# A change to a kernel

A Trainium2 kernel in Tile. Each change is traced through the code before it is run; then its result is given, and at the end why.

## The inputs

From the reference program:

~~~python
D_MODEL = 2048
BATCH = 1
SEQ = 512
DEPTH = 1
DEC_BATCH = 8
DEC_SEQ = 1
PAST_LEN = 4096
PAGE_SIZE = 128
HEAD_DIM = 64
N_HEADS = D_MODEL // HEAD_DIM
N_ATT_HEADS = N_HEADS // 2
N_RWKV_HEADS = N_HEADS - N_ATT_HEADS
D_ATT = N_ATT_HEADS * HEAD_DIM
D_RWKV = N_RWKV_HEADS * HEAD_DIM
QKV_COLS = 3 * D_ATT + 3 * D_RWKV
BRANCHES = ((128, 1), (512, 4), (2048, 16))
W_MAX = max(w for w, _ in BRANCHES)
BAND = 128
NUM_BUCKETS = 32
MAX_DISTANCE = W_MAX
ATT_SCALE = HEAD_DIM ** -0.5
D_FF = -(-8 * D_MODEL // (3 * 256)) * 256
D_DECAY_LORA = 64
D_AAA_LORA = 64
D_MV_LORA = 32
D_GATE_LORA = 160
RMS_EPS = 1e-6
GN_EPS = 64e-5
kernel_name = 'hymba_dilated_attn_rwkv7_adaln_step'
~~~

The reference program's inputs, by name, type and shape:

~~~text
x_prompt: float32 [1, 512, 2048]
x_sample: float32 [8, 1, 2048]
c_prompt: float32 [1, 2048]
c_sample: float32 [8, 2048]
cache_k: float32 [1, 8, 2048, 16, 64]
cache_v: float32 [1, 8, 2048, 16, 64]
state_wkv: float32 [1, 8, 16, 64, 64]
state_shift: float32 [1, 8, 2048]
rel_bias: float32 [32, 16]
ada_w: float32 [1, 2048, 12288]
ada_b: float32 [1, 12288]
norm1_g: float32 [1, 2048]
norm2_g: float32 [1, 2048]
w_in: float32 [1, 2048, 6144]
q_norm_g: float32 [1, 64]
k_norm_g: float32 [1, 64]
mu_wag: float32 [1, 3, 2048]
mu_rkv: float32 [1, 3, 1024]
decay_w0: float32 [1, 1024]
decay_w1: float32 [1, 2048, 64]
decay_w2: float32 [1, 64, 1024]
aaa_a0: float32 [1, 1024]
aaa_w1: float32 [1, 2048, 64]
aaa_w2: float32 [1, 64, 1024]
gate_w1: float32 [1, 2048, 160]
gate_w2: float32 [1, 160, 1024]
vres_mu: float32 [0, 2048]
vres_v0: float32 [0, 1024]
vres_w1: float32 [0, 2048, 32]
vres_w2: float32 [0, 32, 1024]
k_k: float32 [1, 1024]
k_a: float32 [1, 1024]
r_k: float32 [1, 16, 64]
lnx_g: float32 [1, 1024]
lnx_b: float32 [1, 1024]
w_out: float32 [1, 2048, 2048]
w_gu: float32 [1, 2048, 11264]
w_down: float32 [1, 5632, 2048]
~~~

## The kernel

This version passes the check below. Parts that the changes do not touch are left out, as marked.

~~~python
import math
import numpy as np
import concourse.bass as bass
import concourse.tile as tile
from concourse import mybir
F32 = mybir.dt.float32
F32R = mybir.dt.float32r
I32 = mybir.dt.int32
AF = mybir.ActivationFunctionType
ALU = mybir.AluOpType
AX = mybir.AxisListType
PSUM = bass.MemoryType.PSUM
DRAM = bass.MemoryType.DRAM
P = 128
D = 2048
KT = D // P
SEQ = 512
NB = 8
TOK = SEQ + NB
TOKS = TOK + NB
HT = TOK // 2
HS = TOKS // 2
NH = 16
NPR = 8
E = 64
DFF = 5632
FT = DFF // P
DRW = 1024
W_CACHE = 2048
NPOS = 321
POS = ((128, 1920, 1), (96, 1536, 4), (96, 0, 16))
C1 = -0.5 * math.exp(-0.5)
NEG = -1.0e30
RMS_EPS = 1e-6
GN_EPS = 64e-5
def _bucket(d):
    if d < 16:
        return d
    return min(31, 16 + int(math.log(d / 16) / math.log(2048 / 16) * 16))
def _mult(d):
    return int(d <= 128) + int(d % 4 == 0 and d <= 512) + int(d % 16 == 0 and d <= 2048)
def constants():
# ... lines 43 to 49 left out
    c[:, 384:512] = np.tile(np.concatenate([lt, le], 1), (2, 1))
    c[:, 512:640] = np.tile(np.concatenate([le, lt], 1), (2, 1))
    c[:, 640:768] = (np.arange(128) % 64) != 0
    m1 = (s // 32 == t // 32) & (s // 16 % 2 == 0) & (t // 16 % 2 == 1)
    c[:, 768:832] = np.tile(m1, (2, 1))
# ... lines 55 to 66 left out
def hymba_step(tc, a):
    nc = tc.nc
    ve, ac, gp, pe, sp = nc.vector, nc.scalar, nc.gpsimd, nc.tensor, nc.sync
# ... lines 70 to 74 left out
    def mm(out, lhsT, rhs, start=True, stop=True):
        pe.matmul(out, lhsT=lhsT, rhs=rhs, start=start, stop=stop)
# ... lines 77 to 79 left out
    def strassen(mkpool, sfx, ht, NX=8, RAW=2, HL=3, PC=2, PT=1, S4="ps", placed=None):
# ... lines 81 to 83 left out
        def psf(name, tag="ps"):
            return (psG if tag == "ps" else psF).tile([P, 512], F32, tag=tag, name=name, bufs=1)
        def pair_tile(name, tag="pc"):
            return (pt_ if tag == "pt" else tp).tile([P, 2, 2 * ht], F32, tag=tag, name=name, bufs=dict(pc=PC, pt=PT).get(tag, 1))
        def act_blocks(t, name):
            if placed:
                i = turn_[0] % NX
                x = xp[i].tile([P, 2, 7, ht], F32R, tag=f"x{i}", name=f"x7_{name}", bufs=1)
                turn_[0] += 1
            else:
                x = xp.tile([P, 2, 7, ht], F32R, tag="x7", name=f"x7_{name}", bufs=NX)
# ... lines 95 to 105 left out
        def columns(src):
            def load(raw, k, name):
                sp.dma_start(raw.rearrange("p (k m) c -> p k (m c)", k=2), src[k * P : (k + 2) * P, :].rearrange("(k p) m -> p k m", p=P))
            return load
        def product(load, kpairs, xs, name, hook=None):
            M = {m: psf(f"{name}{m}", m) for m in order}
            last = len(xs) - 1
            for i0 in range(0, len(xs), 2):
                nb = min(2, len(xs) - i0)
                tw = wf.tile([P, 2, 8, P], F32, tag="raw", name=f"{name}w{i0}", bufs=RAW)[:, :nb]
# ... lines 116 to 120 left out
                for j in range(nb):
                    i, x = i0 + j, xs[i0 + j]
                    w = wf.tile([P, 2, 7, P], F32R, tag="hl", name=f"{name}hl{i}", bufs=HL)
# ... lines 124 to 147 left out
    with ExitStack() as top:
        def pools(stack):
            return lambda name, bufs=1, **kw: stack.enter_context(tc.tile_pool(reuse_waits="tile", name=name, bufs=bufs, **kw))
        LEFT, RIGHT = "left", "right"
# ... lines 152 to 156 left out
        ident = cp.tile([P, P], F32, name="ident")
        ac.dma_start(ident, a["cst"][:, 0:128])
        bd = ep.tile([P, P], F32, name="bd")
        ac.dma_start(bd, a["cst"][:, 256:384])
        sel4 = ep.tile([P, 32], F32, name="sel4")
        ve.tensor_reduce(sel4, ident.rearrange("p (g e) -> p e g", g=4), axis=AX.X, op=ALU.add)
        def tr(out, in_, n=P):
            pe.transpose(out, in_=in_, identity=ident[:n, 0:n])
        def rsqrt(y, t, x):
            ve.tensor_scalar(y.bitcast(I32), x.bitcast(I32), 1, None, op0=ALU.logical_shift_right)
            ve.tensor_scalar(y.bitcast(I32), y.bitcast(I32), -1, 1597463007, op0=ALU.mult, op1=ALU.add)
            for _ in range(3):
                ve.tensor_mul(t, y, y)
                ve.scalar_tensor_tensor(t, in0=t, scalar=-0.5, in1=x, op0=ALU.mult, op1=ALU.mult)
                ve.scalar_tensor_tensor(y, in0=t, scalar=1.5, in1=y, op0=ALU.add, op1=ALU.mult)
        modT = cp.tile([P, 64, 9], F32, name="modT")
        modS = []
        vT = ep.tile([P, 256], F32, name="vT")
        n2g = cp.tile([P, KT], F32, name="n2g")
        adab = ep.tile([P, 96], F32, name="adab")
# ... lines 177 to 181 left out
        omr = ep.tile([P, 24], F32, name="omr")
        nkk = ep.tile([P, 8], F32, name="nkk")
        oka = ep.tile([P, 8], F32, name="oka")
        A1 = cp.tile([P, KT, 9], F32, name="A1")
        xsT = cp.tile([P, KT, NB], F32, name="xsT")
        mixs = cp.tile([P, KT, NB], F32, name="mixs")
        gs = ep.tile([P, NPR, NB], F32, name="gs")
        rnq = ep.tile([P, NPR, 4, 2], F32, name="rnq")
        ppl = ep.tile([P, NPR, 8], F32, name="ppl")
        c_st = ep.tile([P, KT, 32], F32, name="c_st")
        ones = cp.tile([P, P], F32, name="ones")
        def ada_steps(blk, raws, ptile, copy, split=8, per=1):
# ... lines 194 to 212 left out
        def ada_side(blk, split=KT):
            fill_raw = lambda name, k=0: wf.tile([P, 4, P], F32, tag="raw", name=f"raw_{name}", bufs=NRAW).rearrange("p a b -> p (a b)")
            return ada_steps(blk, fill_raw, psf, fill_raw, split)
        def step(gens):
            while gens:
                try:
                    next(gens[0])
                    return
                except StopIteration:
                    gens.pop(0)
        NRAW, NRAWF, NLW, NRA = 5, 5, 3, 2
        AQ = sp
        pha = mid.enter_context(ExitStack())
        tp, wf, xp, psF, psf, pair_tile, act_blocks, columns, product, combine = strassen(lambda name, **kw: pools(pha)(name, **{"side": RIGHT, **kw}), "a", HS, PC=3)
        pp_ = pools(pha)("par")
        omw = pp_.tile([P, 48], F32, name="omw")
        w0h = pp_.tile([P, 8], F32, name="w0h")
        a0h = pp_.tile([P, 8], F32, name="a0h")
        smp = pp_.tile([P, NPR, 5, NB], F32, name="smp")
        gqk = pp_.tile([P, 2], F32, name="gqk")
# ... lines 233 to 236 left out
        lacc = [la.tile([P, 2, 2 * HS], F32, name=f"lacc{g}") for g in range(2)]
        def lora_part(g, q, n):
            def load(raw, k, name):
                w = la.tile([P, 2, P], F32, tag="lw", name=f"lw_{name}", bufs=NLW)
# ... lines 241 to 252 left out
            M = product(load, kp_h[k2], x7[k2], f"l{g}_{q}")
# ... lines 254 to 257 left out
        with tc.tile_pool(reuse_waits="tile", name="start", bufs=1) as st:
            rows128 = lambda ap: bass.AP(tensor=ap.tensor, offset=0, ap=[[P, int(np.prod(ap.shape)) // P], [1, P]])
            modS.append(st.tile([P, 32, 9], F32, name="modS"))
            crow = st.tile([P, 2, P], F32, name="crow")
            sp.dma_start(crow[:, 0, :], rows128(a["c_sample"]))
            sp.dma_start(crow[:KT, 1, :], rows128(a["c_prompt"]))
            vrows = st.tile([P, 2, P], F32, name="vrows")
# ... lines 265 to 272 left out
            srow = st.tile([P, 2, P], F32, name="srow")
# ... lines 274 to 278 left out
            thc = st.tile([P, 9, KT], F32, name="thc")
# ... lines 280 to 285 left out
            XK = ((0, 7), (7, 14), (14, 16))
            xts = [xp.tile([P, 14 * HS], F32, tag="x7", name=f"xb{i}", bufs=8) for i in range(3)]
            spare = xts[2][:, 8 * P : 28 * P].rearrange("p (n c) -> p n c", c=4 * P)
            turn = [0]
            def raws(name, g):
                turn[0] += 1
                i = turn[0] % (5 + NRA)
                if i < 5:
                    return spare[:, i]
                return st.tile([P, 512], F32, tag="rawa", name=f"raw_{name}", bufs=NRA)
            def copies(name):
                return st.tile([P, 512], F32, tag="adac", name=f"raw_{name}", bufs=1)
            started = {}
            def ada(blk):
                g = started.pop(blk, None) or ada_steps(blk, raws, psf, copies)
                return next(g, None), started.setdefault(blk, g)
            ada(4)
            xbs = []
            ssq = st.tile([P, 6, 4], F32, name="ssq")
# ... lines 305 to 324 left out
            xsn = st.tile([P, KT, NB], F32, name="xsn")
            shT = st.tile([P, KT, NB], F32, name="shT")
            xsq = st.tile([P, P], F32, name="xsq")
            rs8 = st.tile([P, 3, NB], F32, name="rs8")
# ... lines 329 to 340 left out
            nsh = st.tile([P, KT + NB * KT], F32, name="nsh")
            hs4 = st.tile([P, KT, 2 * NB], F32, name="hs4")
            ve.tensor_copy(hs4[:, :, NB:], shT)
            def x_pair(k):
                i, xb = next((i, x) for i, x in enumerate(xbs) if XK[i][0] <= k < XK[i][1])
                t = pair_tile(f"h{k}", "pc")
                for j in range(2):
                    kk = k + j
                    i, xb = next((i, x) for i, x in enumerate(xbs) if XK[i][0] <= kk < XK[i][1])
                    pt = psf(f"px{kk}", ("M4", "M5", "M3", "M7")[kk % 4])
                    for b in range(4):
                        tr(pt[:, b * 128 : (b + 1) * 128], xb[:, b, (kk - XK[i][0]) * P : (kk - XK[i][0] + 1) * P])
                    ac.copy(t[:, j, :SEQ], pt)
                return t
# ... lines 355 to 379 left out
            nso = st.tile([P, 2, P], F32, name="nso")
# ... lines 381 to 393 left out
        mixd = [dr.tile([2, P, SEQ], F32, name=f"mixd{i}") for i in range(NPR)]
        wsd = dr.tile([5, NB, DRW], F32, name="wsd")
        BLK = E * E + E
        nds = [dr.tile([16, BLK], F32, name=f"nd{i}") for i in range(2)]
        xds = [dr.tile([2, 16, BLK], F32, name=f"xd{i}") for i in range(2)]
        lsd = dr.tile([NPR, 3, P, TOK], F32, name="lsd")
        sqd = dr.tile([3, NPR, NB, P], F32, name="sqd")
        prd = dr.tile([3, NPR, P, SEQ], F32, name="prd")
        rvd = dr.tile([NPR, P, SEQ], F32, name="rvd")
        abd = dr.tile([2, NPR, P, 2 * SEQ], F32, name="abd")
        bvd = dr.tile([NPR, P, SEQ], F32, name="bvd")
        pqd = dr.tile([3, NPR, P, SEQ], F32, name="pqd")
        tabd = dr.tile([NH, 640], F32, name="tabd")
        skew = dr.tile([NH, P, 640], F32, name="skew")
        hb = (slice(0, 64), slice(64, 128))
        OT, OR, OX = ve, ve, ve
        DQ, DB, DN = sp, ac, sp
        NW2 = 2
        NBIG, ADA, ADB, SD, SE, SF = 4, 8, 24, 2, 4, 2
        with tc.tile_pool(reuse_waits="tile", name="lora", bufs=1) as lp:
            def lt(name, n=TOK):
                return pair_tile(name)[:, 0, :n]
# ... lines 416 to 420 left out
            zdt = lambda name: lp.tile([P, TOK], F32R, name=name)
# ... lines 422 to 440 left out
            wst = wf.tile([P, 2, 8, P], F32, tag="raw", name="w32", bufs=2).rearrange("p x a c -> p (x a) c")
# ... lines 442 to 444 left out
            for i in range(2):
                k8 = slice(8 * i, 8 * i + 8)
                wm = wst[:, 4 + 4 * i : 8 + 4 * i].rearrange("p a (k m e) -> p (a k) m e", m=2, e=32)
                w4 = wf.tile([P, 2, 7, P], F32R, tag="hl", name=f"w4{i}", bufs=3).rearrange("p x a e -> p (x a) e")[:, :8]
# ... lines 449 to 454 left out
            sel = tp.tile([P, HS], F32, tag="m1", name="sel", bufs=1)[:, :192].rearrange("p (m i e) -> p m i e", m=2, i=3)
# ... lines 456 to 484 left out
            def w2_tile(name, srcs):
                raw = la.tile([P, 2, P], F32, tag="lw", name=f"w2r{name}", bufs=NLW).rearrange("p a b -> p (a b)")
                hi, lo = (lp.tile([P, 2 * P], F32R, tag=f"w2{x}", name=f"w2{x}{name}", bufs=NW2) for x in "hl")
                row = 0
                for x in srcs:
                    sp.dma_start(raw[row : row + x.shape[0]], x)
                    row += x.shape[0]
                ac.copy(hi[:row], raw[:row])
                return raw, hi, lo
# ... lines 494 to 536 left out
        with tc.tile_pool(reuse_waits="tile", name="pre", bufs=1) as ip:
            smask = ip.tile([P, P], F32, name="smask")
            ac.dma_start(smask, a["cst"][:, 640:768])
            big = lambda name: ip.tile([P, SEQ], F32, tag="big", name=name, bufs=NBIG)
            hf_ = lambda tag, name, w=256: ip.tile([P, w], F32, tag=tag, name=name, bufs=1)
# ... lines 542 to 563 left out
            def rwkv_pre(pr, hf):
# ... lines 565 to 583 left out
                rq = ip.tile([P, 4], F32, tag="prq", name=f"rq{pr}{hf}", bufs=2)
# ... lines 585 to 591 left out
                AR, BK = hf_("pAR", f"pAR{pr}{hf}", 512), hf_("pBK", f"pBK{pr}{hf}", 512)
# ... lines 593 to 613 left out
            def attn_in(q, j, c):
                pr0 = 2 * q
                if j < 2:
# ... lines 617 to 626 left out
                    st_ = ip.tile([P, 3, 2, 5, 2], F32, tag="ast", name=f"ast{q}{j}", bufs=2)
# ... lines 628 to 638 left out
                smq = ip.tile([NB, 256], F32, tag="smq", name=f"smq{q}{j}", bufs=1)
# ... lines 640 to 673 left out
            def sample_in():
                for p in range(0, NPR, 4):
                    pw = psf(f"pw{p}")
                    for i in range(4):
                        tr(pw[:40, i * P : (i + 1) * P], smp[:, p + i].rearrange("p s b -> p (s b)"))
                    smt = big(f"smt{p}")[:40]
                    ve.tensor_copy(smt, pw[:40])
                    DQ.dma_start(wsd[:, :, p * P : (p + 4) * P].rearrange("s b c -> (s b) c"), smt)
                    yield
            def bias_table():
                oh = pair_tile("oh", "ps").rearrange("p a t -> p (a t)")[:33, :640]
                DQ.dma_start(oh, a["oh"][:, :640])
                rb = ip.tile([33, NH], F32, name="rb0")
# ... lines 687 to 697 left out
            def side():
                count[0] += 1
                step(urgent)
                if count[0] % SD == 0:
                    step(lazy or idle)
# ... lines 703 to 716 left out
        with ExitStack() as wk_stack:
# ... lines 718 to 722 left out
            NPS, NPA, NPT, NPG, SP, SPL, PER = 1, 2, 2, 1, 1, 8, 4
            NAR, NGM, NDB, NX2, NAG, NMT = 4, 6, 5, 1, 2, 1
            R1, R2, R3, NI, NXI, NBT = 1, 0, 0, 2, 1, 2
            NTA, NTB, NTC, NZ, NL, NKV, NRA = 6, 5, 5, 6, 2, 3, 2
            psC = wk_stack.enter_context(tc.tile_pool(reuse_waits="tile", name="psC", bufs=1, space=PSUM, side=RIGHT))
            psB = wk_stack.enter_context(tc.tile_pool(reuse_waits="tile", name="psB", bufs=1, space=PSUM))
            ps = lambda name: psC.tile([P, 512], F32, tag="ps", name=name, bufs=NPS)
            psa = lambda name: psB.tile([P, 512], F32, tag="psa", name=name, bufs=NPA)
            pst = lambda name: psB.tile([P, 512], F32, tag="pst", name=name, bufs=NPT)
            pss_ = lambda name: psB.tile([P, 512], F32, tag="pss", name=name, bufs=1)
            pa = lambda name: psB.tile([P, 512], F32, tag="pa", name=name, bufs=NPG)
            psd_ = lambda name: psB.tile([P, 512], F32, tag="psd", name=name, bufs=1)
            psf_, psz, LT = pss_, ps, 0
            def tl(tag, bufs, w=TOKS, wk=wk):
                return lambda name, n=w: wk.tile([P, w], F32, tag=tag, name=name, bufs=bufs)[:, :n]
# ... lines 738 to 740 left out
            tsq, tao = tl("sq", 2, 256), tl("ao", 2, SEQ)
            tar, tbk, dg, dkv, dd = tl("ar", NAR, 1024, wl), tl("bk", 2, 1024, wi), tl("gm", NGM, 1024, wl), tl("kv", NKV, 1024), tl("db", NDB, 1024, wl)
            dbk = tl("dbk", NBT, 1024, wl) if R3 else dd
            ti = tl("i16", NI, 512, wi) if R1 else tb
# ... lines 745 to 749 left out
            def sm(name, shape, bufs=2, tag=None):
                return wk.tile(shape, F32, tag=tag or name, name=name, bufs=bufs)
            cst = wi.tile([P, 576], F32, name="cst")
            ac.dma_start(cst[:, :256], a["cst"][:, 384:640])
            ac.dma_start(cst[:, 256:], a["cst"][:, 768:])
            perm = wx.tile([P, P], F32, name="perm")
            ac.dma_start(perm, a["cst"][:, 128:256])
            gmask = cst[:, :256].rearrange("p (a b) -> p a b", a=2)
            m1 = cst[:, 256:320]
            eye16 = cst[:, 320:576]
            ohs = wk.tile([33, NPOS], F32, name="ohs")
            rbx = wk.tile([33, NPR, NB, 2], F32, name="rbx")
# ... lines 762 to 764 left out
            DB.dma_start(rb[:32, :], a["rel_bias"])
            ve.tensor_copy(rbx, rb.rearrange("p (r h) -> p r h", h=2).unsqueeze(2).to_broadcast([33, NPR, NB, 2]))
            todo = []
            raws = lambda name, g: wk.tile([P, PER, 512], F32, tag="rawa", name=f"raw_{name}", bufs=NRA)
            copies = lambda name: wk.tile([P, 512], F32, tag="adac", name=name, bufs=1)
            todo += [ada_steps(b, raws, psd_, copies, SPL, PER) for b in range(ADA, ADB)]
            def fill(n=1):
                for _ in range(n):
                    step(todo)
            late = []
            OK, OE, OA, OB, OW, OG = gp, gp, gp, gp, ve, ve
            eye2 = wi.tile([P, E], F32, name="eye2")
            ve.tensor_add(eye2, ident[:, 0:64], ident[:, 64:128])
            Sall = [wl.tile([P, 9, P], F32, name=f"Sall{i}") for i in range(2)]
            for x in Sall:
                gp.memset(x, 0.0)
            def rwkv_pair(pr):
                AR, BK, bv = tar(f"AR{pr}"), tbk(f"BK{pr}"), tbv(f"bv{pr}")
                sp.dma_start(BK, abd[1, pr])
                sp.dma_start(AR, abd[0, pr])
                ARv = AR.rearrange("p (b s t) -> p b s t", s=4, t=E)
                UV = dd(f"UV{pr}").rearrange("p (c h e) -> p c h e", h=2, e=E)
                UVf = UV.rearrange("p (b c) h e -> p b c (h e)", c=2)
                vsrc = rvd[pr].rearrange("p (b e) -> p b e", b=4)
                sp.dma_start(UVf[64:, :, 0, :], vsrc[:64])
                sp.dma_start(UVf[:64, :, 1, :], vsrc[64:])
                sp.dma_start(bv, bvd[pr])
                GM = [dg(f"GM{pr}{i}").rearrange("p (c b h t) -> p c b h t", b=2, c=2, h=2) for i in range(2)]
                for i in range(2):
                    for h in range(2):
                        rows = slice(h * 64, h * 64 + 64)
                        pg = pa(f"pg{pr}{i}{h}").rearrange("p (b c t) -> p c b t", b=2, c=2)
                        for b in range(2):
                            for c in range(2):
                                cc = slice((4 * i + 2 * b + c) * 128, (4 * i + 2 * b + c + 1) * 128)
                                mm(pg[:, c, b, :], BK[rows, cc], AR[rows, cc])
                        ve.tensor_tensor(GM[i][:, :, :, h], pg, gmask.unsqueeze(2).to_broadcast([P, 2, 2, P]), op=ALU.mult)
                def gm(b, c, h, rows, cols):
                    return GM[b // 2][rows, c, b % 2, h, cols]
                nd, xd = nds[pr % 2], xds[pr % 2]
                for c in range(2):
                    for i in range(2):
                        DN.dma_start(nd[c * 8 + 4 * i : c * 8 + 4 * i + 4, : E * E].rearrange("i (s t) -> s i t", t=E),
                                     GM[i].rearrange("p c b h t -> p c (b h) t")[hb[c], c, :, hb[c]])
                dap = lambda ap, x, o, dims: bass.AP(tensor=ap.tensor, offset=ap.offset + x * 16 * BLK + o, ap=dims)
                i16 = ti(f"i16{pr}", 512)[:64]
# ... lines 811 to 813 left out
                XI = xi.rearrange("p (x e) -> p x e", x=2)
                X = XI[:, 0, :].rearrange("p (s t) -> p s t", t=16)
# ... lines 816 to 819 left out
                for s in range(6, -1, -1):
                    n = 7 - s
                    tv = tmp[:, : 128].rearrange("p (m e) -> p m e", m=2)[:, :, : n * n].rearrange("p m (t s) -> p m t s", t=n)
                    ve.tensor_tensor(tv, I8[:, :, s, s + 1 : 8].unsqueeze(2).to_broadcast([64, 2, n, n]),
                                     X8[:, :, s + 1 : 8, s + 1 : 8].rearrange("p m s t -> p m t s"), op=ALU.mult)
                    ve.tensor_reduce(X8[:, :, s, s + 1 : 8], tv, axis=AX.X, op=ALU.add)
                t3 = tmp.rearrange("p (s t k) -> p s t k", s=8, t=8)
                sh8 = [64, 8, 8, 8]
                ve.tensor_tensor(t3, I16[:, 0:8, 8:16].unsqueeze(2).to_broadcast(sh8),
                                 X[:, 8:16, 8:16].rearrange("p k t -> p t k").unsqueeze(1).to_broadcast(sh8), op=ALU.mult)
                ex = XI[:, 1, 0:64].rearrange("p (s t) -> p s t", t=8)
                ve.tensor_reduce(ex, t3, axis=AX.X, op=ALU.add)
                ve.tensor_tensor(t3, X[:, 0:8, 0:8].unsqueeze(2).to_broadcast(sh8),
                                 ex.rearrange("p k t -> p t k").unsqueeze(1).to_broadcast(sh8), op=ALU.mult)
                ve.tensor_reduce(X[:, 0:8, 8:16], t3, axis=AX.X, op=ALU.add)
                ve.tensor_copy(XI[:, 1, :].rearrange("p (t s) -> p t s", s=16), X.rearrange("p s t -> p t s"))
                XX = [txx(f"XX{pr}{x}", 512).rearrange("p (i t) -> p i t", t=E) for x in range(2)]
                for x in range(2):
                    DN.dma_start(dap(xd, x, 0, [[16 * E + 16, 64], [E, 16], [1, 16]]), XI[:, x, :].rearrange("p (s t) -> p s t", t=16))
                for x in range(2):
                    for c in range(2):
                        DN.dma_start(XX[x][hb[c]], xd[x, c * 8 : c * 8 + 8, : E * E].rearrange("i (s t) -> s i t", t=E))
                E1 = tb(f"E1{pr}", 512).rearrange("p (b h t) -> p b h t", b=4, h=2)
                for c in range(2):
                    for i in range(2):
                        OE.tensor_tensor(E1[hb[c], 2 * i : 2 * i + 2], GM[i][hb[c], c, :, :, hb[c]],
                                         m1[hb[c]].unsqueeze(1).unsqueeze(1).to_broadcast([64, 2, 2, E]), op=ALU.mult)
                E1f = E1.rearrange("p b h t -> p (b h) t")
                pq = psa(f"pq{pr}").rearrange("p (i t) -> p i t", t=E)
                for c in range(2):
                    for i in range(8):
                        mm(pq[hb[c], i, :], E1f[hb[c], i, :], XX[1][hb[c], i, :])
                Q = tb(f"Q{pr}", 512).rearrange("p (i t) -> p i t", t=E)
                ac.copy(Q, pq)
                px = psa(f"px{pr}").rearrange("p (i t) -> p i t", t=E)
                pxt = psa(f"pxt{pr}").rearrange("p (i t) -> p i t", t=E)
                for c in range(2):
                    for i in range(8):
                        mm(px[hb[c], i, :], Q[hb[c], i, :], XX[0][hb[c], i, :])
                        mm(pxt[hb[c], i, :], XX[0][hb[c], i, :], Q[hb[c], i, :])
                X2 = wi.tile([P, 512], F32, tag="x2", name=f"X2{pr}", bufs=NX2).rearrange("p (i t) -> p i t", t=E)
                X2T = tb(f"X2T{pr}", 512).rearrange("p (i t) -> p i t", t=E)
                ve.tensor_add(X2, XX[0], px)
                ve.tensor_add(X2T, XX[1], pxt)
                pq2 = psa(f"pq2{pr}").rearrange("p (i t) -> p i t", i=8)
                for c in range(2):
                    top_, bot = slice(c * 64, c * 64 + 32), slice(c * 64 + 32, c * 64 + 64)
                    for i in range(8):
                        mm(pq2[bot, i, :32], gm(i // 2, c, i % 2, top_, slice(c * 64 + 32, c * 64 + 64)), X2T[top_, i, :32])
                Q2 = tq2(f"Q2{pr}", 256).rearrange("p (i t) -> p i t", i=8)
                px2 = psa(f"px2{pr}").rearrange("p (i t) -> p i t", i=8)
                for c in range(2):
                    top_, bot = slice(c * 64, c * 64 + 32), slice(c * 64 + 32, c * 64 + 64)
                    ac.copy(Q2[bot], pq2[bot, :, :32])
                    for i in range(8):
                        mm(px2[top_, i, :32], Q2[bot, i, :], X2[bot, i, 32:])
                    ve.tensor_copy(X2[top_, :, 32:], px2[top_, :, :32])
                BKt = dbk(f"BKt{pr}").rearrange("p (c e) -> p c e", c=8)
                for q in range(2):
                    pbk = psa(f"pbk{pr}{q}")
                    for c in range(4):
                        tr(pbk[:, c * 128 : (c + 1) * 128], BK[:, (4 * q + c) * 128 : (4 * q + c + 1) * 128])
                    ac.copy(BKt[:, 4 * q : 4 * q + 4, :], pbk.rearrange("p (c e) -> p c e", c=4))
                AG = wi.tile([P, 8, 2, E], F32, tag="ag", name=f"AG{pr}", bufs=NAG)
                pat = psa(f"pat{pr}")
                for c in range(2):
                    for b in range(4):
                        mm(pat[hb[c], b * 128 : (b + 1) * 128], ARv[:, b, 3 * c, :], ident)
                ac.copy(AG[:, :, 1, :], pat.rearrange("p (i e) -> p i e", e=E))
                pgv = psa(f"pgv{pr}")
                for c in range(2):
                    for i in range(8):
                        mm(pgv[hb[c], i * 64 : i * 64 + 64], gm(i // 2, c, i % 2, hb[1 - c], hb[c]), UV[hb[1 - c], i // 2 * 2 + c, i % 2, :])
                ac.copy(AG[:, :, 0, :], pgv.rearrange("p (i e) -> p i e", e=E))
                XA = txa(f"XA{pr}", 512).rearrange("p (b h e) -> p b h e", b=4, h=2)
                for q in range(2):
                    pu = psa(f"pu{pr}{q}").rearrange("p (b h x e) -> p b h x e", b=2, h=2, x=2)
                    for c in range(2):
                        for i in range(4):
                            mm(pu[hb[c], i // 2, i % 2], X2[hb[c], 4 * q + i, :], AG[hb[c], 4 * q + i])
                    for c in range(2):
                        ac.copy(UV[hb[c], 4 * q + c : 4 * q + 4 : 2], pu[hb[c], :, :, 0, :])
                    ac.copy(XA[:, 2 * q : 2 * q + 2], pu[:, :, :, 1, :])
                Mt = wl.tile([P, 4, 2, E], F32, tag="mt", name=f"Mt{pr}", bufs=NMT)
                for c in range(2):
                    pxa = psa(f"pxa{pr}{c}")
                    for i in range(8):
                        o_ = i // 2 * 64
                        mm(pxa[hb[i % 2], o_ : o_ + 64], AG[hb[c], i, 1, :], X2[hb[c], i, :])
                    for i in range(8):
                        b, h = i // 2, i % 2
                        o_ = 256 + b * 64
                        mm(pxa[hb[h], o_ : o_ + 64], XA[hb[c], b, h, :], BKt[hb[c], 2 * b + c, h * 64 : h * 64 + 64])
                    ac.copy(ARv[:, :, 3 * c, :], pxa[:, :256].rearrange("p (b t) -> p b t", b=4))
                    ve.tensor_tensor(Mt[:, :, c, :], pxa[:, 256:].rearrange("p (b t) -> p b t", b=4),
                                     eye2.unsqueeze(1).to_broadcast([P, 4, E]), op=ALU.add)
                return lambda: chain(pr, AR, Mt, UV, BKt, GM, gm, bv)
            def chain(pr, AR, Mt, UV, BKt, GM, gm, bv):
                S = Sall[pr % 2]
# ... lines 919 to 921 left out
                for ch in range(8):
                    for h in range(2):
                        mm(pc_[hb[h], ch, :], BKt[:, ch, h * 64 : h * 64 + 64], UV[:, ch, h, :], start=True, stop=(ch == 0))
                    if ch:
                        for h in range(2):
                            mm(pc_[hb[h], ch, :], Mt[hb[h], ch // 2, ch % 2, :], S[hb[h], ch, hb[h]], start=False, stop=True)
                    for h in range(2):
                        ac.activation(S[hb[h], ch + 1, hb[h]], pc_[hb[h], ch, :], AF.Copy, scale=ppl[hb[h], pr, ch : ch + 1])
                if LT == 1 and late:
                    late.pop()()
                Y = tcn(f"Y{pr}", 512).rearrange("p (b e) -> p b e", b=4)
                for q in range(2):
                    zy = psz(f"zy{pr}{q}").rearrange("p (c e) -> p c e", c=4)
                    for c in range(4):
                        if q or c:
                            mm(zy[:, c, :], AR[:, (4 * q + c) * 128 : (4 * q + c + 1) * 128], S[:, 4 * q + c, :])
                    for c in range(2):
                        n0 = 2 if q == 0 and c == 0 else 0
                        u = UV[hb[c], 4 * q + c + n0 : 4 * q + 4 : 2].rearrange("p b h e -> p b (h e)")
                        ve.tensor_add(u, u, zy[hb[c], c + n0 :: 2, :])
                    q2 = slice(2 * q, 2 * q + 2)
                    if q == 0:
                        gp.memset(Y[64:, 0], 0.0)
                    for c in range(2):
                        n0 = 1 if q == 0 and c == 0 else 0
                        ac.copy(Y[hb[1 - c], 2 * q + n0 : 2 * q + 2], zy[hb[1 - c], c + 2 * n0 :: 2, :])
                    z2 = psz(f"z2{pr}{q}").rearrange("p (b e) -> p b e", b=4)
                    for c in range(4):
                        b, R_ = 2 * q + c // 2, hb[1 - c % 2]
                        for h in range(2):
                            mm(z2[R_, c // 2, h * 64 : h * 64 + 64], gm(b, c % 2, h, slice(0, 128), R_), UV[:, 4 * q + c, h, :])
                    ve.tensor_add(Y[:, q2], Y[:, q2], z2[:, :2])
                if LT == 2 and late:
                    late.pop()()
                def finish():
                    pf = psf_(f"pf{pr}")
                    for h in range(2):
                        mm(pf[:64, h * 64 : h * 64 + 64], S[:, 8, hb[h]], ident[:, hb[h]])
                    so = wx.tile([64, P], F32, tag="so", name=f"so{pr}", bufs=1)
                    ve.tensor_copy(so, pf[:64, :128])
# ... lines 962 to 964 left out
                    st_ = wx.tile([P, 3, 8], F32, tag="gst", name=f"gst{pr}", bufs=2)
                    ve.tensor_reduce(st_[:, 0, :], Yg, axis=AX.X, op=ALU.add)
                    ve.tensor_scalar(st_[:, 0, :], st_[:, 0, :], 1.0 / E, None, op0=ALU.mult)
                    OG.tensor_tensor(Yg, Yg, st_[:, 0, :].unsqueeze(2).to_broadcast([P, 8, E]), op=ALU.subtract)
                    y2 = tcn(f"y2{pr}", 512).rearrange("p (i e) -> p i e", e=E)
                    ac.activation(y2, Yg, AF.Square)
                    ve.tensor_reduce(st_[:, 0, :], y2, axis=AX.X, op=ALU.add)
                    ve.tensor_scalar(st_[:, 0, :], st_[:, 0, :], 1.0 / E, GN_EPS, op0=ALU.mult, op1=ALU.add)
                    rsqrt(st_[:, 1, :], st_[:, 2, :], st_[:, 0, :])
                    OG.tensor_tensor(Yg, Yg, st_[:, 1, :].unsqueeze(2).to_broadcast([P, 8, E]), op=ALU.mult)
                    gg = tcn(f"gg{pr}", SEQ)
                    sp.dma_start(gg, lsd[pr, 2, :, :SEQ])
# ... lines 977 to 985 left out
            def rwkv_sample():
                T5 = tt("T5", 320).rearrange("p (j e) -> p j e", j=5)
                sp.dma_start(T5, wsd.rearrange("s b (h e) -> (b h) s e", e=E))
                ph = tt("ph", 320).rearrange("p (j e) -> p j e", j=5)
                for j, n in enumerate(("k_k", "k_a", "r_k", "lnx_g", "lnx_b")):
                    DB.dma_start(ph[:, j, :], bass.AP(tensor=a[n].tensor, offset=0, ap=[[0, NB], [E, NH], [1, E]]))
                r, k, v, w, aa = (T5[:, j, :] for j in range(5))
# ... lines 993 to 1009 left out
                for q in range(4):
                    qi = slice(16 * q, 16 * q + 16)
                    S = dkv(f"S{q}").rearrange("p (i j) -> p i j", j=E)
                    tm = dkv(f"tm{q}").rearrange("p (i j) -> p i j", j=E)
                    sa = sm("sa", [P, 16])
                    sp.dma_start(S, Sv[:, qi, :])
                    bj = lambda x: x.unsqueeze(1).to_broadcast([P, 16, E])
                    bi = lambda x: x.unsqueeze(2).to_broadcast([P, 16, E])
                    ve.tensor_tensor(tm, S, bj(a1), op=ALU.mult)
                    ve.tensor_reduce(sa, tm, axis=AX.X, op=ALU.add)
                    ve.tensor_tensor(S, S, bj(w), op=ALU.mult)
                    ve.tensor_tensor(tm, bi(sa), bj(b0), op=ALU.mult)
                    ve.tensor_tensor(S, S, tm, op=ALU.add)
                    gp.tensor_tensor(tm, bi(v[:, qi]), bj(kp), op=ALU.mult)
                    ve.tensor_tensor(S, S, tm, op=ALU.add)
                    DB.dma_start(So[:, qi, :], S)
                    ve.tensor_tensor(tm, S, bj(r), op=ALU.mult)
                    ve.tensor_reduce(y[:, qi], tm, axis=AX.X, op=ALU.add)
                ve.tensor_reduce(ss[:, 3:4], y, axis=AX.X, op=ALU.add)
                ve.tensor_scalar(ss[:, 3:4], ss[:, 3:4], 1.0 / E, None, op0=ALU.mult)
# ... lines 1030 to 1041 left out
                for h in range(2):
                    rows = slice(h * 64, h * 64 + 64)
                    ve.tensor_mul(mixs[rows, NPR:, :], pyv[rows, h], gs[rows])
            kc = a["cache_k"][0].rearrange("b w h e -> w b (h e)")
            vc = a["cache_v"][0].rearrange("b w h e -> w b (h e)")
            def attn_pair(pr):
                c0 = pr * P
                q, kn, vt_ = (tqk(f"{n}{pr}") for n in ("aq", "ak", "av"))
                for j, x in enumerate((q, kn, vt_)):
                    sp.dma_start(x, pqd[j, pr])
                vt_ = vt_.rearrange("p (b e) -> p b e", b=4)
                rn = rnq[:, pr]
                at = tao(f"at{pr}", SEQ)
                Ts = []
                for h in range(2):
                    T = wk.tile([P, 512], F32, tag="T", name=f"T{pr}{h}", bufs=2)
                    sp.dma_start(T, bass.AP(tensor=skew.tensor, offset=skew[2 * pr + h].offset + 127, ap=[[639, P], [1, 512]]))
                    Ts.append(T)
                zs, zts = {}, {}
                def scores(qi):
                    nk = 128 * (qi + 1)
                    for h in range(2):
                        hr = slice(h * 64, h * 64 + 64)
                        pz = pst(f"pz{pr}{h}{qi}")
                        mm(pz[:, :nk], q[hr, qi * 128 : (qi + 1) * 128], kn[hr, :nk])
                        z = tz(f"z{pr}{h}{qi}", nk)
                        ve.scalar_tensor_tensor(z, in0=pz[:, :nk], scalar=rn[:, qi, h : h + 1], in1=Ts[h][:, 384 - 128 * qi :],
                                                op0=ALU.mult, op1=ALU.add)
                        mx = sm("mx", [P, 3], 4)
                        ve.tensor_reduce(mx[:, 0:1], z, axis=AX.X, op=ALU.max, negate=True)
                        ac.activation(z, z, AF.Exp, bias=mx[:, 0:1], accum_out=mx[:, 1:2])
                        ve.reciprocal(mx[:, 2:3], mx[:, 1:2])
                        ac.activation(z, z, AF.Copy, scale=mx[:, 2:3])
                        zs[qi, h] = z
                def values(qi):
                    nk = 128 * (qi + 1)
                    for h in range(2):
                        pzt = pst(f"pzt{pr}{h}{qi}")
                        for j in range(qi + 1):
                            tr(pzt[:, j * 128 : (j + 1) * 128], zs[qi, h][:, j * 128 : (j + 1) * 128])
                        zt = tz(f"zt{pr}{h}{qi}", nk)
                        ac.copy(zt, pzt[:, :nk])
                        zts[qi, h] = zt
                    po = pst(f"po{pr}{qi}")
                    for h in range(2):
                        hr = slice(h * 64, h * 64 + 64)
                        for j in range(qi + 1):
                            mm(po[hr, :128], vt_[:, j, hr], zts[qi, h][:, j * 128 : (j + 1) * 128], start=(j == 0), stop=(j == qi))
                    ve.tensor_copy(at[:, qi * 128 : (qi + 1) * 128], po[:, :128])
                scores(0)
                scores(1)
# ... lines 1093 to 1100 left out
                DB.dma_start(qb, bass.AP(tensor=sqd.tensor, offset=sqd[0, pr].offset, ap=[[0, P], [1, 1024]]))
                def rows(src, j, i, name):
                    n, row0, step = POS[i]
                    t = dkv(name)
                    tv = t.rearrange("p (b e) -> p b e", b=NB)
                    sp.dma_start(tv[:n], src[row0 : row0 + (n - 1) * step + 1 : step, :, c0 : c0 + P])
                    if i == 2:
                        sp.dma_start(t[n : n + 1, :], sqd[j, pr].rearrange("b e -> (b e)").unsqueeze(0))
                        n += 1
                    return t, n
                lg = sm("lg", [P, 3, 16], 1)
                pz = pss_(f"pzs{pr}")
                o0 = 0
                for i in range(3):
                    K, n = rows(kc, 1, i, f"K{pr}{i}")
                    OK.tensor_mul(K[:n], K[:n], qb[:n])
                    ve.tensor_reduce(lg[:n, i, :], K[:n].rearrange("p (g e) -> p g e", e=E), axis=AX.X, op=ALU.add)
                    mm(pz[:16, o0 : o0 + n], lg[:n, i, :], ident[:n, 0:n], start=True, stop=False)
                    mm(pz[:16, o0 : o0 + n], rbx[:, pr].rearrange("p b h -> p (b h)"), ohs[:, o0 : o0 + n], start=False, stop=True)
                    o0 += n
                mx = sm("mxs", [16, 3], 1)
                z = tz(f"zs{pr}", NPOS)[:16]
                ve.tensor_reduce(mx[:, 0:1], pz[:16, :NPOS], axis=AX.X, op=ALU.max, negate=True)
                ac.activation(z, pz[:16, :NPOS], AF.Exp, bias=mx[:, 0:1], accum_out=mx[:, 1:2])
                ve.reciprocal(mx[:, 2:3], mx[:, 1:2])
                ve.tensor_scalar(z, z, mx[:, 2:3], None, op0=ALU.mult)
# ... lines 1127 to 1129 left out
                o0 = 0
                for i, n in enumerate((128, 96, 97)):
                    tr(pzt[:n, i * 16 : i * 16 + 16], z[:, o0 : o0 + n], 16)
                    ac.copy(pt_[:n, i, :16], pzt[:n, i * 16 : i * 16 + 16])
                    o0 += n
                pov = pss_(f"pov{pr}")
                for i in range(3):
                    V, n = rows(vc, 2, i, f"V{pr}{i}")
                    for j in range(4):
                        mm(pov[32 * j : 32 * j + 32, :256], pt_[:n, i, :], V[:n, j * 256 : j * 256 + 256],
# ... lines 1140 to 1149 left out
            HC, HR, HA, HF, HS_ = 3000, 0, 0, 0, 0
            def at_priority(n, f, *args):
                if not n:
                    return f(*args)
                with tc.high_priority(offset=n):
                    return f(*args)
            chains = [None] * NPR
            SEQ_ = "f2 r0 r1 c0 a0 f3 r2 c1 S a1 f3 r3 c2 a2 f3 r4 c3 a3 f3 r5 c4 a4 f3 r6 c5 a5 f3 r7 c6 a6 f3 c7 L a7 f3 f99"
# ... lines 1158 to 1174 left out
        tp, wf, xp, psF, psf, pair_tile, act_blocks, columns, product, combine = strassen(
            pool, "f", HT, placed=(wts_, xpool, tmp_, sB, pt_), PT=2, S4="pt")
        NRAW = NRAWF
        count = [0]
        rest = [[ada_side(b) for b in range(ADB, 20)], [ada_side(b, SF) for b in range(max(ADB, 20), 24)]]
        def fill_f(i):
            def hook():
                count[0] += 1
                if count[0] % SE == 0:
                    step(rest[i])
            return hook
        y = yp.tile([P, KT, TOK], F32, name="y")
# ... lines 1187 to 1193 left out
        ssum = sB.tile([P, TOK], F32, name="ssum")
        for u in range(KT // 2):
            M = product(columns(w_out[:, u * 256 : (u + 1) * 256]), kp_o, xs, f"o{u}", hook=fill_f(0))
# ... lines 1197 to 1222 left out
        po = psF.tile([P, 512], F32, tag="M1", name="n2", bufs=1)
# ... lines 1224 to 1226 left out
        rt = sB.tile([P, 3, 5], F32, name="rt")
# ... lines 1228 to 1233 left out
        rs2 = [psF.tile([P, 512], F32, tag=order[1 + i], name=f"rs2{i}", bufs=1) for i in range(2)]
# ... lines 1235 to 1254 left out
        actd = [dr.tile([P, 2, TOK], F32, name=f"actd{u}") for u in range(FT // 2)]
# ... lines 1256 to 1264 left out
        YD = 2
# ... lines 1266 to 1295 left out
        for i in range(4):
            pt = psF.tile([P, 512], F32, tag=order[i], name=f"pys{i}", bufs=1)
# ... lines 1298 to 1302 left out
_INS = ["x_prompt", "x_sample", "c_prompt", "c_sample", "cache_k", "cache_v", "state_wkv", "state_shift", "rel_bias",
# ... lines 1304 to 1306 left out
_OUTS = [("y_prompt", (1, 512, 2048)), ("y_sample", (8, 1, 2048)),
# ... lines 1308 to 1311 left out
def kernel(**inputs):
# ... lines 1313 to 1317 left out
    for name, x in [(n, inputs[n]) for n in _INS] + [("cst", cst), ("oh", oh)]:
        x = np.ascontiguousarray(x)
        arrays[f"in_{name}"] = x
        args[name] = nc.dram_tensor(f"in_{name}", x.shape, mybir.dt.from_np(x.dtype), kind="ExternalInput").ap()
    for name, shape in _OUTS:
        args[name] = nc.dram_tensor(f"out_{name}", shape, F32, kind="ExternalOutput").ap()
# ... lines 1324 to 1328 left out
~~~

## The check

Each version is built for the chip and then run in the instruction-level simulator with its race detector on. The run must end, and the outputs must be finite and agree with the reference within bounds. A version can fail by a data race, a semaphore race, a deadlock, NaN or inf, wrong values, a read of memory that it has not written, or a refusal by the build. The simulator fills memory that was never written with NaN and refuses most reads of bytes that still belong to an earlier tile. Tile gives a tile its slot at its first write; tiles of one tag take their slots in the order in which the code first writes them, while other ready work may be reordered; a deadlock over slots is found when the kernel is built.

## Change 1, to the kernel above

~~~diff
--- before.py
+++ after.py
@@ -791,14 +791,14 @@
                 sp.dma_start(bv, bvd[pr])
                 GM = [dg(f"GM{pr}{i}").rearrange("p (c b h t) -> p c b h t", b=2, c=2, h=2) for i in range(2)]
                 for i in range(2):
+                    pg = [f(f"pg{pr}{i}{h}").rearrange("p (b c t) -> p c b t", b=2, c=2) for h, f in enumerate((pa, psa))]
+                    for b in range(2):
+                        for c in range(2):
+                            cc = slice((4 * i + 2 * b + c) * 128, (4 * i + 2 * b + c + 1) * 128)
+                            for h in range(2):
+                                mm(pg[h][:, c, b, :], BK[hb[h], cc], AR[hb[h], cc])
                     for h in range(2):
-                        rows = slice(h * 64, h * 64 + 64)
-                        pg = pa(f"pg{pr}{i}{h}").rearrange("p (b c t) -> p c b t", b=2, c=2)
-                        for b in range(2):
-                            for c in range(2):
-                                cc = slice((4 * i + 2 * b + c) * 128, (4 * i + 2 * b + c + 1) * 128)
-                                mm(pg[:, c, b, :], BK[rows, cc], AR[rows, cc])
-                        ve.tensor_tensor(GM[i][:, :, :, h], pg, gmask.unsqueeze(2).to_broadcast([P, 2, 2, P]), op=ALU.mult)
+                        ve.tensor_tensor(GM[i][:, :, :, h], pg[h], gmask.unsqueeze(2).to_broadcast([P, 2, 2, P]), op=ALU.mult)
                 def gm(b, c, h, rows, cols):
                     return GM[b // 2][rows, c, b % 2, h, cols]
                 nd, xd = nds[pr % 2], xds[pr % 2]
@@ -846,33 +846,36 @@
                                          m1[hb[c]].unsqueeze(1).unsqueeze(1).to_broadcast([64, 2, 2, E]), op=ALU.mult)
                 E1f = E1.rearrange("p b h t -> p (b h) t")
                 pq = psa(f"pq{pr}").rearrange("p (i t) -> p i t", t=E)
-                for c in range(2):
-                    for i in range(8):
+                for i in range(8):
+                    for c in range(2):
                         mm(pq[hb[c], i, :], E1f[hb[c], i, :], XX[1][hb[c], i, :])
                 Q = tb(f"Q{pr}", 512).rearrange("p (i t) -> p i t", t=E)
                 ac.copy(Q, pq)
                 px = psa(f"px{pr}").rearrange("p (i t) -> p i t", t=E)
                 pxt = psa(f"pxt{pr}").rearrange("p (i t) -> p i t", t=E)
-                for c in range(2):
-                    for i in range(8):
+                for i in range(8):
+                    for c in range(2):
                         mm(px[hb[c], i, :], Q[hb[c], i, :], XX[0][hb[c], i, :])
+                for i in range(8):
+                    for c in range(2):
                         mm(pxt[hb[c], i, :], XX[0][hb[c], i, :], Q[hb[c], i, :])
                 X2 = wi.tile([P, 512], F32, tag="x2", name=f"X2{pr}", bufs=NX2).rearrange("p (i t) -> p i t", t=E)
                 X2T = tb(f"X2T{pr}", 512).rearrange("p (i t) -> p i t", t=E)
                 ve.tensor_add(X2, XX[0], px)
                 ve.tensor_add(X2T, XX[1], pxt)
                 pq2 = psa(f"pq2{pr}").rearrange("p (i t) -> p i t", i=8)
-                for c in range(2):
-                    top_, bot = slice(c * 64, c * 64 + 32), slice(c * 64 + 32, c * 64 + 64)
-                    for i in range(8):
-                        mm(pq2[bot, i, :32], gm(i // 2, c, i % 2, top_, slice(c * 64 + 32, c * 64 + 64)), X2T[top_, i, :32])
+                ht_ = [(slice(c * 64, c * 64 + 32), slice(c * 64 + 32, c * 64 + 64)) for c in range(2)]
+                for i in range(8):
+                    for c, (top_, bot) in enumerate(ht_):
+                        mm(pq2[bot, i, :32], gm(i // 2, c, i % 2, top_, bot), X2T[top_, i, :32])
                 Q2 = tq2(f"Q2{pr}", 256).rearrange("p (i t) -> p i t", i=8)
                 px2 = psa(f"px2{pr}").rearrange("p (i t) -> p i t", i=8)
-                for c in range(2):
-                    top_, bot = slice(c * 64, c * 64 + 32), slice(c * 64 + 32, c * 64 + 64)
+                for top_, bot in ht_:
                     ac.copy(Q2[bot], pq2[bot, :, :32])
-                    for i in range(8):
+                for i in range(8):
+                    for top_, bot in ht_:
                         mm(px2[top_, i, :32], Q2[bot, i, :], X2[bot, i, 32:])
+                for top_, bot in ht_:
                     ve.tensor_copy(X2[top_, :, 32:], px2[top_, :, :32])
                 BKt = dbk(f"BKt{pr}").rearrange("p (c e) -> p c e", c=8)
                 for q in range(2):
@@ -882,36 +885,38 @@
                     ac.copy(BKt[:, 4 * q : 4 * q + 4, :], pbk.rearrange("p (c e) -> p c e", c=4))
                 AG = wi.tile([P, 8, 2, E], F32, tag="ag", name=f"AG{pr}", bufs=NAG)
                 pat = psa(f"pat{pr}")
-                for c in range(2):
-                    for b in range(4):
+                for b in range(4):
+                    for c in range(2):
                         mm(pat[hb[c], b * 128 : (b + 1) * 128], ARv[:, b, 3 * c, :], ident)
                 ac.copy(AG[:, :, 1, :], pat.rearrange("p (i e) -> p i e", e=E))
                 pgv = psa(f"pgv{pr}")
-                for c in range(2):
-                    for i in range(8):
+                for i in range(8):
+                    for c in range(2):
                         mm(pgv[hb[c], i * 64 : i * 64 + 64], gm(i // 2, c, i % 2, hb[1 - c], hb[c]), UV[hb[1 - c], i // 2 * 2 + c, i % 2, :])
                 ac.copy(AG[:, :, 0, :], pgv.rearrange("p (i e) -> p i e", e=E))
                 XA = txa(f"XA{pr}", 512).rearrange("p (b h e) -> p b h e", b=4, h=2)
                 for q in range(2):
                     pu = psa(f"pu{pr}{q}").rearrange("p (b h x e) -> p b h x e", b=2, h=2, x=2)
-                    for c in range(2):
-                        for i in range(4):
+                    for i in range(4):
+                        for c in range(2):
                             mm(pu[hb[c], i // 2, i % 2], X2[hb[c], 4 * q + i, :], AG[hb[c], 4 * q + i])
                     for c in range(2):
                         ac.copy(UV[hb[c], 4 * q + c : 4 * q + 4 : 2], pu[hb[c], :, :, 0, :])
                     ac.copy(XA[:, 2 * q : 2 * q + 2], pu[:, :, :, 1, :])
                 Mt = wl.tile([P, 4, 2, E], F32, tag="mt", name=f"Mt{pr}", bufs=NMT)
+                pxa = [psa(f"pxa{pr}{c}") for c in range(2)]
+                for i in range(8):
+                    o_ = i // 2 * 64
+                    for c in range(2):
+                        mm(pxa[c][hb[i % 2], o_ : o_ + 64], AG[hb[c], i, 1, :], X2[hb[c], i, :])
+                for i in range(8):
+                    b, h = i // 2, i % 2
+                    o_ = 256 + b * 64
+                    for c in range(2):
+                        mm(pxa[c][hb[h], o_ : o_ + 64], XA[hb[c], b, h, :], BKt[hb[c], 2 * b + c, h * 64 : h * 64 + 64])
                 for c in range(2):
-                    pxa = psa(f"pxa{pr}{c}")
-                    for i in range(8):
-                        o_ = i // 2 * 64
-                        mm(pxa[hb[i % 2], o_ : o_ + 64], AG[hb[c], i, 1, :], X2[hb[c], i, :])
-                    for i in range(8):
-                        b, h = i // 2, i % 2
-                        o_ = 256 + b * 64
-                        mm(pxa[hb[h], o_ : o_ + 64], XA[hb[c], b, h, :], BKt[hb[c], 2 * b + c, h * 64 : h * 64 + 64])
-                    ac.copy(ARv[:, :, 3 * c, :], pxa[:, :256].rearrange("p (b t) -> p b t", b=4))
-                    ve.tensor_tensor(Mt[:, :, c, :], pxa[:, 256:].rearrange("p (b t) -> p b t", b=4),
+                    ac.copy(ARv[:, :, 3 * c, :], pxa[c][:, :256].rearrange("p (b t) -> p b t", b=4))
+                    ve.tensor_tensor(Mt[:, :, c, :], pxa[c][:, 256:].rearrange("p (b t) -> p b t", b=4),
                                      eye2.unsqueeze(1).to_broadcast([P, 4, E]), op=ALU.add)
                 return lambda: chain(pr, AR, Mt, UV, BKt, GM, gm, bv)
             def chain(pr, AR, Mt, UV, BKt, GM, gm, bv):
@@ -946,10 +951,10 @@
                         n0 = 1 if q == 0 and c == 0 else 0
                         ac.copy(Y[hb[1 - c], 2 * q + n0 : 2 * q + 2], zy[hb[1 - c], c + 2 * n0 :: 2, :])
                     z2 = psz(f"z2{pr}{q}").rearrange("p (b e) -> p b e", b=4)
-                    for c in range(4):
+                    for n in range(8):
+                        c, h = n // 4 * 2 + n % 2, n // 2 % 2
                         b, R_ = 2 * q + c // 2, hb[1 - c % 2]
-                        for h in range(2):
-                            mm(z2[R_, c // 2, h * 64 : h * 64 + 64], gm(b, c % 2, h, slice(0, 128), R_), UV[:, 4 * q + c, h, :])
+                        mm(z2[R_, c // 2, h * 64 : h * 64 + 64], gm(b, c % 2, h, slice(0, 128), R_), UV[:, 4 * q + c, h, :])
                     ve.tensor_add(Y[:, q2], Y[:, q2], z2[:, :2])
                 if LT == 2 and late:
                     late.pop()()
@@ -1060,12 +1065,12 @@
                 zs, zts = {}, {}
                 def scores(qi):
                     nk = 128 * (qi + 1)
+                    pzs = [pst(f"pz{pr}{h}{qi}") for h in range(2)]
                     for h in range(2):
-                        hr = slice(h * 64, h * 64 + 64)
-                        pz = pst(f"pz{pr}{h}{qi}")
-                        mm(pz[:, :nk], q[hr, qi * 128 : (qi + 1) * 128], kn[hr, :nk])
+                        mm(pzs[h][:, :nk], q[hb[h], qi * 128 : (qi + 1) * 128], kn[hb[h], :nk])
+                    for h in range(2):
                         z = tz(f"z{pr}{h}{qi}", nk)
-                        ve.scalar_tensor_tensor(z, in0=pz[:, :nk], scalar=rn[:, qi, h : h + 1], in1=Ts[h][:, 384 - 128 * qi :],
+                        ve.scalar_tensor_tensor(z, in0=pzs[h][:, :nk], scalar=rn[:, qi, h : h + 1], in1=Ts[h][:, 384 - 128 * qi :],
                                                 op0=ALU.mult, op1=ALU.add)
                         mx = sm("mx", [P, 3], 4)
                         ve.tensor_reduce(mx[:, 0:1], z, axis=AX.X, op=ALU.max, negate=True)
@@ -1083,10 +1088,9 @@
                         ac.copy(zt, pzt[:, :nk])
                         zts[qi, h] = zt
                     po = pst(f"po{pr}{qi}")
-                    for h in range(2):
-                        hr = slice(h * 64, h * 64 + 64)
-                        for j in range(qi + 1):
-                            mm(po[hr, :128], vt_[:, j, hr], zts[qi, h][:, j * 128 : (j + 1) * 128], start=(j == 0), stop=(j == qi))
+                    for j in range(qi + 1):
+                        for h in range(2):
+                            mm(po[hb[h], :128], vt_[:, j, hb[h]], zts[qi, h][:, j * 128 : (j + 1) * 128], start=(j == 0), stop=(j == qi))
                     ve.tensor_copy(at[:, qi * 128 : (qi + 1) * 128], po[:, :128])
                 scores(0)
                 scores(1)
~~~

### Trace

1. Hunks in order.
- `pg`: the h=0 and h=1 Gram tiles become live together, h=0 from tag `pa` (NPG=1), h=1 from tag `psa` (NPA=2). Matmuls alternate over h.
- `pq`, `px`, `pxt`: i outer, c inner; `px` is fully issued before `pxt`; tag `psa`.
- `pq2`, `Q2`, `px2`, `X2`: both `Q2` copies come first, then 16 matmuls, then both `X2` copies.
- `pat`, `pgv`, `pu`: loop swap inside one `psa` tile each.
- `pxa`: two `psa` tiles live together; the `ARv` and `Mt` evacuations move to the end.
- `z2`: eight matmuls re-indexed by n; tag `ps`.
- `scores`: two `pst` tiles (NPT=2) written before either is read.
- `po`: two accumulation groups interleaved in one bank.
No tag, bufs value or semaphore line is added.

2. Slots for `pg`. Can the two `psa` slots deadlock? At i=0, `pg[0]` takes the single `pa` slot and `pg[1]` one `psa` slot. The two `ve.tensor_tensor(GM[i][:, :, :, h], pg[h], ...)` lines free them and need only the eight matmuls, the `GM` slot and `gmask`. At i=1, `pg[0]` waits for the i=0, h=0 multiply and `pg[1]` takes the other `psa` slot. The last earlier `psa` tiles are `pxa[0]` and `pxa[1]` of the previous pair, freed by lines inside that pair's `rwkv_pair`. The `GM` slot wait (NGM=6, three pairs) is on `chain(pr-3)`. In the printed lines `chain` uses `psz` and `psf_`; the tile behind `pc_` is left out. In `SEQ_`, c0 precedes r2 and c(pr-2) precedes every later r(pr). No cycle results from the printed lines. The banks stay at ps 1, psa 2, pst 2, pss 1, pa 1, psd 1, which is 8.

3. Values of `pg`. At i=1, b=1, c=1, `cc` is 896:1024, inside the 1024 columns. `hb[h]` equals the old `rows`. The operands come from different row halves and the outputs go to different tiles, so consecutive row tiles write different banks. Each output block is written once with start and stop.

4. `pq`, `px`, `pxt`, `pu`. `mm(pq[hb[c], i, :], E1f[hb[c], i, :], XX[1][hb[c], i, :])` at i=0 writes partitions 0-63 from rows 0-63, then partitions 64-127 from rows 64-127, in one bank. Is that a bank collision between row tiles? The Trainium skill, PSUM — Partial Sum Buffer, warns that different row tiles cannot use one bank at the same time. It also reports the measured TensorE collision for one bank × quadrant, and quotes that different quadrants of a bank may be accessed together. Here c=0 covers quadrants 0-1 and c=1 covers quadrants 2-3, so the outputs share no quadrant. The adjacency is real, and it now occurs 15 times per tile where it occurred once, at the c boundary. A bank-wide check would flag it. The bytes and quadrants written are disjoint, which is what closes it. `px` and `pxt` hold two slots, read by `ve.tensor_add(X2, XX[0], px)` and `ve.tensor_add(X2T, XX[1], pxt)`. `pq` is released by `ac.copy(Q, pq)` before `pxt` needs its slot.

5. `pgv`, `pat`. `pgv` reads rows `hb[1 - c]` and writes `hb[c]`: c=0 writes quadrants 0-1, c=1 writes quadrants 2-3, columns i*64, last 448:512. `pat` contracts over all 128 rows and differs only by column tile. All matmuls are single, so cleared written-bits lose no partial sum.

6. `pq2`, `px2`. `ht_` is (0:32, 32:64) and (64:96, 96:128). `bot` equals the old column slice `c*64+32 : c*64+64`. `pq2` writes quadrants 1 and 3; `px2` writes quadrants 0 and 2. Does a moved read see a changed value? `px2` reads `X2[bot, i, 32:]`, and the copy writes `X2[top_, :, 32:]`, which are different partitions. `Q2[bot]` for both c is written by `ac.copy` before the first `px2` matmul. Only written partitions and columns `:32` are read back.

7. `pxa`. Both slots are needed together. The previous tiles are `pu` q=0 and q=1, released by the `UV` and `XA` copies, which do not depend on `pxa`. The second loop reads `XA`, written by those same copies. At i=0, c=0 goes to `pxa[0]` and c=1 to `pxa[1]`, so each bank receives one row half only. Coverage: i=0..7 gives h=0,1 with `o_` 0..192, then 256..448, so all 128 × 512 elements are written in each tile. `ac.copy(ARv[:, :, 3 * c, :], ...)` overwrites `AR` slots 0 and 3. The earlier readers, `pat` and the Gram matmuls, precede it in code, and the `pxa` matmuls do not read `AR`. The following pair's `pg[1]` at i=0 waits for one `pxa` slot to be released.

8. `z2`. n=0..7 gives (c,h) = (0,0), (1,0), (0,1), (1,1), (2,0), (3,0), (2,1), (3,1): all eight pairs once. The contraction is 128 rows. The outputs are `R_` = 64:128 for even c and 0:64 for odd c, at block c//2 and columns h*64. `z2[:, :2]` is fully written before `ve.tensor_add`.

9. `scores`. `pzs[0]` and `pzs[1]` take both `pst` slots, each released by its `scalar_tensor_tensor` into `z`. That write needs a `tz` slot (NZ=6, if `tz` uses it; its line is left out). Could a held `pst` slot block the release of a `tz` slot? `z` is freed by the transposes in `values`, which need a `pst` slot. scores(0) and scores(1) take 4 `tz` tiles, and values(0) takes two more. The order after `scores(1)` is left out. The `tz` order is unchanged by the diff. The `pst` order stays pz h0, pz h1, and only the second matmul moves ahead of `z` h0. `z` h0 waits on tiles from calls earlier in the code, whose `pst` tiles are first written before `pzs`. So `pzs[1]` cannot take a slot those calls need.

10. `po`. For qi=1 the order is (j0,h0,start), (j0,h1,start), (j1,h0,stop), (j1,h1,stop). Does the second start wipe the first group's bits? The same PSUM page gives the zero region as the bank times the quadrants written. h=1 writes `po[64:128]` and clears quadrants 2-3, while h=0's sum sits in quadrants 0-1. At j=1 each group finds its bits set and adds. For qi=0 both are single matmuls; for qi=3 each group has four terms. `vt_[:, j, hb[h]]` gives 64 columns, matching 64 output partitions.

11. Weighing. No certain fault appears. The indices are preserved, and the new pairs of live tiles fit NPA=2 and NPT=2. The riskiest new accesses are the alternating row-half writes into one bank in `pq`, `px`, `pxt`, `pq2`, `px2`, `pgv` and `pu`, closed by the disjoint output partitions (`pq[hb[c], i, :]` and the `top_`/`bot` slices). Next are the interleaved groups in `po`, closed by `po[hb[h], :128]`. A bank-conflict report remains possible, and a slot cycle through left-out lines is less likely. The version is expected to pass.

Verdict before the run: it passes the check (chance of passing: 77 in 100).

### Result

The version passed the check. It also gave the right result on a Trainium2 chip.

## Why change 1 passed

A near version failed with a data race:

~~~text
PsumBankConflict: PSUM bank conflict (core 0): PE WRITE(pg000_9192) and the earlier PE WRITE(pg000_9192) both use PSUM bank 1, partitions 0-31, and nothing orders them: the earlier instruction is PE instruction #5121 and engine PE is only synchronized with PE instructions through #5116. PSUM collision: two Tensor Engine matmuls from different row tiles (stationary operands at SBUF partitions 0 and 64, tiling mode 64x128) write the same PSUM bank quadrant (partitions 0-127 and 0-127) without ordering. The PE array runs different row tiles of one tiling mode concurrently; on trn2 this is NRT error 1004 (PSUM_COLLISION) at 4 or more fp32 columns per matmul and silently wrong sums at 1-2 columns [cut]
~~~

From that version to this one:

~~~diff
--- before.py
+++ after.py
@@ -792,11 +792,12 @@
                 GM = [dg(f"GM{pr}{i}").rearrange("p (c b h t) -> p c b h t", b=2, c=2, h=2) for i in range(2)]
                 for i in range(2):
+                    pg = [f(f"pg{pr}{i}{h}").rearrange("p (b c t) -> p c b t", b=2, c=2) for h, f in enumerate((pa, psa))]
                     for b in range(2):
-                        pg = pa(f"pg{pr}{i}{b}").rearrange("p (c h t) -> p c h t", c=2, h=2)
                         for c in range(2):
                             cc = slice((4 * i + 2 * b + c) * 128, (4 * i + 2 * b + c + 1) * 128)
                             for h in range(2):
-                                mm(pg[:, c, h, :], BK[hb[h], cc], AR[hb[h], cc])
-                        ve.tensor_tensor(GM[i][:, :, b], pg, gmask.unsqueeze(2).to_broadcast([P, 2, 2, P]), op=ALU.mult)
+                                mm(pg[h][:, c, b, :], BK[hb[h], cc], AR[hb[h], cc])
+                    for h in range(2):
+                        ve.tensor_tensor(GM[i][:, :, :, h], pg[h], gmask.unsqueeze(2).to_broadcast([P, 2, 2, P]), op=ALU.mult)
                 def gm(b, c, h, rows, cols):
                     return GM[b // 2][rows, c, b % 2, h, cols]
~~~

The exposed place is the Gram loop. `mm(pg[h][:, c, b, :], BK[hb[h], cc], AR[hb[h], cc])` alternates operands starting at partitions 0 and 64, and each matmul writes all 128 output partitions. The line `pg = [f(...) for h, f in enumerate((pa, psa))]` keeps it right, because each row half gets its own live tile and bank.

The near version issued `mm(pg[:, c, h, :], ...)` with both h in one `pa` tile. Its message names `pg000_9192` twice, with stationary operands at partitions 0 and 64 and outputs on 0-127. The stationary operand is `BK[hb[h], cc]`, which starts at partition 0 for h=0 and at 64 for h=1, so the colliding pair is an h=0 and an h=1 matmul. The original kernel was safe because h was outside the b and c loops, with one tile per i and h, and each new tile in the single `pa` slot waits for the multiply that reads the previous one.

The rule comes from the message: unordered matmuls from different row tiles of one tiling mode must not write one bank quadrant. The Trainium skill, PSUM — Partial Sum Buffer, measures the same. It also quotes AWS's wider ban on a whole bank, which the message does not apply.

`pq`, `px`, `pxt`, `pgv`, `pu`, `pq2` and `px2` alternate row tiles within one bank, but on disjoint quadrants. `pxa[c]` and `pzs[h]` use separate tiles. The chip run was right. The near version on a chip: not run.

The trace in hindsight. Step 3 decided it: separate tiles for the two row halves. Steps 4 to 6 and 10 closed other banks by quadrant, and step 7 closed `pxa` by separate tiles.

Step 4's "15 times per tile" holds for `pq`, `px` and `pxt` (16 matmuls each). It is false for `pu`, whose 8 matmuls alternate 7 times.

Steps 2 and 7 missed that releasing `pxa` needs the single `Mt` slot (NMT=1), freed by the previous pair's `chain`. Step 2 rested on the left-out `pc_` tile, and step 9 on the left-out `tz` line and call order.

The result settles both open doubts of step 11: no bank conflict was reported and no slot cycle arose.

To carry over. When a loop swap interleaves matmuls whose operands start at different partitions, list each output's bank and 32-partition quadrants. Outputs that share a bank and quadrant need separate PSUM tiles where the matmuls are of one tiling mode and nothing orders them, and the pool tags must have slots for the tiles now live together.
